# A change to a kernel

A Trainium2 kernel in raw Bass for eight cores. Each change is traced through the code before it is run; then its result is given, and at the end why.

## The inputs

From the reference program:

~~~python
D_MODEL = 1024
BATCH = 8
SEQ = 2048
DEPTH = 1
N_MEM = 256
EPS = 1e-6
MLA_HEADS = 8
MLA_NOPE = 64
MLA_ROPE = 32
MLA_V = 64
MLA_Q_RANK = 384
MLA_KV_RANK = 256
ROPE_THETA = 10000.0
Q_BLOCK = 128
GLA_HEADS = 4
GLA_DK = 64
GLA_DV = 128
GLA_GATE_RANK = 16
GLA_TAU = 16.0
GLA_CHUNK = 64
X_HEADS = 4
X_DH = 128
D_FF = 2816
N_BRANCH = 3
IN_WIDTHS = (MLA_Q_RANK, MLA_KV_RANK, MLA_ROPE,
             GLA_HEADS * GLA_DK, GLA_HEADS * GLA_DK, GLA_HEADS * GLA_DV, GLA_GATE_RANK, GLA_HEADS * GLA_DV,
             X_HEADS * X_DH,
             N_BRANCH * D_MODEL)
D_IN = (MLA_Q_RANK + MLA_KV_RANK + MLA_ROPE + 2 * GLA_HEADS * GLA_DK + 2 * GLA_HEADS * GLA_DV
        + GLA_GATE_RANK + X_HEADS * X_DH + N_BRANCH * D_MODEL)
kernel_name = "hybrid_mla_gla_xattn_macaron"
def setup_inputs(seed: int = 0) -> dict:
    key = jax.random.key(seed)
    ks = iter(jax.random.split(key, 40))
    L, D, F = DEPTH, D_MODEL, D_FF
    def w(shape, fan_in):
        return jax.random.normal(next(ks), shape, jnp.float32) * (fan_in ** -0.5)
    def gain(shape):
        return 1.0 + 0.05 * jax.random.normal(next(ks), shape, jnp.float32)
    def bias(shape, s=0.1):
        return s * jax.random.normal(next(ks), shape, jnp.float32)
    x = jax.random.normal(next(ks), (BATCH, SEQ, D), jnp.float32)
    mem = jax.random.normal(next(ks), (BATCH, N_MEM, D), jnp.float32)
    start = jax.random.randint(next(ks), (BATCH, 1), 0, 4096, dtype=jnp.int32)
    positions = (start + jnp.arange(SEQ, dtype=jnp.int32)[None, :]).astype(jnp.int32)
    return {
        "x": x, "mem": mem, "positions": positions,
        "ffn1_norm": gain((L, D)), "ffn1_wg": w((L, D, F), D), "ffn1_wu": w((L, D, F), D), "ffn1_wd": w((L, F, D), F),
        "mix_norm": gain((L, D)), "mem_norm": gain((L, D)),
        "w_in": w((L, D, D_IN), D), "gate_bias": bias((L, N_BRANCH, D)),
        "mla_q_norm": gain((L, MLA_Q_RANK)),
        "mla_w_uq": w((L, MLA_Q_RANK, MLA_HEADS * (MLA_NOPE + MLA_ROPE)), MLA_Q_RANK),
        "mla_kv_norm": gain((L, MLA_KV_RANK)),
        "mla_w_ukv": w((L, MLA_KV_RANK, MLA_HEADS * (MLA_NOPE + MLA_V)), MLA_KV_RANK),
        "mla_w_o": w((L, MLA_HEADS * MLA_V, D), MLA_HEADS * MLA_V),
        "gla_w_a2": w((L, GLA_GATE_RANK, GLA_HEADS * GLA_DK), GLA_GATE_RANK),
        "gla_b_a": bias((L, GLA_HEADS * GLA_DK)),
        "gla_o_norm": gain((L, GLA_DV)),
        "gla_w_o": w((L, GLA_HEADS * GLA_DV, D), GLA_HEADS * GLA_DV),
        "x_w_kv": w((L, D, 2 * X_HEADS * X_DH), D),
        "x_w_o": w((L, X_HEADS * X_DH, D), X_HEADS * X_DH),
        "w_out": w((L, D, D), D),
        "ffn2_norm": gain((L, D)), "ffn2_wg": w((L, D, F), D), "ffn2_wu": w((L, D, F), D), "ffn2_wd": w((L, F, D), F),
        "final_norm": gain((D,)),
    }
~~~

## The kernel

This version passes the check below. Parts that the changes do not touch are left out, as marked.

~~~python
import math
import numpy as np
import concourse.bass as bass
import concourse.mybir as mybir
from concourse.bass_utils import run_bass_kernel_spmd
F32 = mybir.dt.float32
BF16 = mybir.dt.bfloat16
I32 = mybir.dt.int32
AF = mybir.ActivationFunctionType
ALU = mybir.AluOpType
D = 1024
S = 2048
# ... lines 13 to 15 left out
TT = 512
NT = S // TT
ND = DFF // 128
# ... lines 19 to 29 left out
PARTS = ((0, 4), (4, 3), (7, 4), (11, 4), (15, 3), (18, 4))
WIDE = ((0, 6), (6, 6), (12, 6), (18, 4))
JOINT = {1: (0, 1, 2), 2: (2, 3)}
CLOSING = (0, 1, 2)
MZ_END = (3, 0, 1)
NRING = 7
def norm_steps(w, t):
    return [("sq", w, t, c) for c in range(8)] + [("on", w, t)] + [("nm", w, t, c) for c in range(8)]
def down_steps(f, s, t):
    return [("dn", f, s, c, t) for c in range(8)]
def joint(pace, f, side):
    for s in range(1, len(PARTS) - 1):
        base, ns = PARTS[s]
        for j in range(base, base + ns):
            for t in JOINT[f]:
                pace.put(("gu", f, j, t))
                for x in side[:1]:
                    pace.all(x)
                side = side[1:]
        for t in JOINT[f]:
            pace.all(down_steps(f, s, t))
    assert not side
def closing_runs(f, w, order):
    s = len(PARTS) - 1
    base, ns = PARTS[s]
    return ([("gu", f, j, t) for t in order for j in range(base, base + ns)], [x for t in order for x in down_steps(f, s, t)],
            [x for t in order for x in norm_steps(w, t)])
def wide_steps(f, t):
    o = []
    for s, (base, ns) in enumerate(WIDE):
        o += [("gx", f, j, t) for j in range(base, base + ns)]
# ... lines 61 to 82 stand in the diff
            + [("uk", t, j) for j in range(2)] + [("lo", t, "q")] + [("uk", t, j) for j in (2, 3)] + [("uv", t, i) for i in range(4)])
def query_steps(t, heads):
    return [("q", t, h) for h in heads]
def gates_steps(t):
    return ([("gv", t, 0), ("ga", t), ("gv", t, 1), ("gv", t, 2), ("ge", t), ("gv", t, 3)]
            + [("gq", t, p) for p in range(2)] + [("gk", t, p) for p in range(2)] + [("kt", t)])
def chunk_steps(t):
    o = [("cha", t, 0), ("chd", t, 0)]
    for i in range(4):
        o.append(("cho", t, i))
        if i < 3:
# ... lines 94 to 123 left out
def cost(step):
    k = step[0]
    if k in ("gu", "gw", "gx"):
        return 16
    if k in ("dn", "dx"):
        return (PARTS if k == "dn" else WIDE)[step[2]][1]
# ... lines 130 to 139 left out
    if k in ("on", "cha", "chd", "chn", "xs", "sc"):
# ... lines 141 to 144 left out
    if k == "dg":
        return (1, 1, 0.5)[step[3]]
    if k == "lo":
        return 1
    return 0
OPS = {"xa": "cS", "xr": "le", "xn": "L", "gu": "sL", "gw": "LsLL", "gx": "tLL", "dn": "L", "dx": "L", "sq": "cL", "on": "le", "nm": "L", "const": "L" * 14,
       "rope": "M" * 7, "rope1": "M" * 5, "rope2": "nS", "mq": "c", "mo": "le", "mn": "M" * 8, "mk": "c", "mv": "c",
       "tl": "MMMMMLLL", "q": "cL", "sc": "e", "nrm": "leL", "ga": "eellXX", "ge": "eeeeSS", "gq": "LL", "gk": "L", "kt": "L", "xq": "L",
       "cha": "L", "chd": "SSSS", "cho": "c", "chn": "leL", "xs": "e", "xv": "leL", "gr": "tLM", "out": "L", "dh": "Mc", "zr": "le",
       "zs": "M"}
# ... lines 155 to 162 stand in the diff
        return "cc" if by_act(step) else "LL"
    if k == "ls":
        return "ccL" if step[2] == "kv" else "ccLc"
    if k == "lo":
        return "leMM" if step[2] == "kv" else "leMMM"
    if k == "dg":
        return "eSS" if step[3] == 1 else "eS"
    if k == "mz":
        return "tL" if step[3] == 2 else "tLL"
    return OPS.get(k, "")
def needs(step):
    k, t, i = step[0], (*step, 0)[1], step[-1]
    if k == "pv":
        d = i - 4 * t
        return [("sc", *step[1:]) if d < 0 else ("dg", t, step[2], (0, 1, 2, 1)[d]), ("uv", t, 3)]
    if k in ("sc", "dg"):
        return [("q", t, step[2]), ("uk", t, step[2] // 2), ("tl", t), ("nm", "n", t - 1, 7) if t else ("nm", "u", CLOSING[-1], 7)]
    if k == "nrm":
        return [("pv", t, i, 4 * t + 2), ("q", t, 7)] + ([("mz", t - 1, *MZ_END)] if t else [("dn", 1, len(PARTS) - 1, 7, 2)])
# ... lines 182 to 188 stand in the diff
        return [("ls", t, i)]
    if k in ("uk", "uv"):
        return [("lo", t, "kv")]
    if k == "q":
        return [("lo", t, "q")]
    if k == "ga":
        return [("tl", t)]
    if k == "gu":
        if t == 2:
            return [("nm", "n", i, 7)] + ([("nm", "z", 1, 7)] if step[2] == 0 else [])
        return [("nm", "x", i, 7) if i >= 2 else ("xn", i, 7)]
    if k == "gx":
        before = {(1, 3): ("nm", "x", 3, 7), (2, 0): ("nm", "u", 3, 7), (2, 1): ("nm", "z", 0, 7)}[t, i]
# ... lines 202 to 208 stand in the diff
    if k == "kv":
        return [("nm", "u", t, 7)] + ([("out", t - 1, 7), ("nm", "n", t - 1, 3)] if t else []) + ([("gx", 2, ND - 1, 0)] if t == 3 else [])
    if k == "gv" and i == 0:
        return [("lo", t, "q")]
    if k == "xq":
        return [("kt", t)] + ([("xv", t, i - 2)] if i >= 2 else [])
    if k == "gq":
        return [("ge", t)]
    if k == "kt":
        return [("gk", t, 1)]
# ... lines 219 to 224 left out
    if k == "chn":
        return [("cho", t, i)] + ([("mz", t - 1, 3, 1, 1)] if t else [("dn", 1, len(PARTS) - 1, 7, 0)])
# ... lines 227 to 230 left out
    if k == "gr":
        return [("chn", t, 3), ("xv", t, 3), ("nm", "u", t, 7)]
    if k == "mz":
        return [[("nrm", t, 7), ("gr", t, 3)], [("gr", t, 3)], [("xv", t, 3), ("gr", t, 3)]][step[3]]
    if k == "out":
        return [("mz", t, 3, 0, 1)] + ([("dx", 1, len(WIDE) - 1, 7, 3)] if t == 3 else [])
    if k == "sq":
        w, t = step[1:3]
        full, wide = ("dn", len(PARTS) - 1), ("dx", len(WIDE) - 1)
        if w == "n":
            return [("out", t, i)]
        if w == "x":
            return []
        kind, last = wide if (w, t) in (("u", 3), ("z", 0), ("z", 1)) else full
        return [(kind, 1 if w == "u" else 2, last, i, t)]
# ... lines 246 to 251 stand in the diff
    if b[0] == "gu":
        return len(JOINT[b[1]])
    if b[0] == "dn":
        return 4 * len(JOINT[b[1]]) + (4 if b[1:3] == (2, len(PARTS) - 1) else 0)
    return USES[b[0]]
class Pace:
    def __init__(self):
        self.order, self.when = [], {}
        self.free = [0.0, 0.0, 0.0]
        self.table = {"ln"}
        self.squares = self.moved = 0.0
        self.turn = 0
# ... lines 264 to 266 left out
    def empty(self, b):
        return self.ready.get(self.held[b][1][0], NEVER) if b in self.held else 0.0
# ... lines 269 to 275 left out
            chosen[n] = b
            t = max(t, self.empty(b))
        return t, chosen
    def transfer(self, b, n, moved):
        if n < NRING:
            return moved, 0.0
        wide = from_f32(b)
        end = max(self.freed.get(self.loads[n - NRING], NEVER) if n - NRING < len(self.loads) else NEVER, moved) + (3.1 if wide else 1.6)
        return end, end + (2.8 if wide else 2.2)
    def begin(self, s):
# ... lines 286 to 291 stand in the diff
        n, moved = len(self.loads), self.moved
        for b in blocks(s):
            if b not in self.left:
                moved, landing = self.transfer(b, n, moved)
                t = max(t, landing)
                n += 1
        if cost(s) == 0:
            t = max(t, self.free[1 if operations(s).islower() or s[0] == "sq" else 2] - PATIENCE)
        return max(t, self.free[0])
    def rank(self, s, progress, main, i):
        seed = SEEDS[min(self.turn // SEGMENT, len(SEEDS) - 1)]
        a, b = ((seed * (self.turn * 31 + i * 7 + k) * 2654435761 >> 7) % 1024 / 1024 for k in (1, 2))
        wait = max(self.begin(s) - self.free[0], SLACK)
        return wait + WAIT_SHARE * a, progress + PROGRESS_SHARE * b * (seed > 0) - (LEAD if main else 0.0) - (0.0 if cost(s) else LIGHT), i
    def put(self, s):
# ... lines 307 to 325 left out
        for n, b in self.choose(s)[1].items():
            kind, end = tiles(s)[n]
            self.bank[s, n] = b, self.held.get(b, (None, None))[1]
# ... lines 329 to 338 left out
    def all(self, steps):
        for s in steps:
            self.put(s)
    def weave(self, *groups, until=None):
        runs = [(g, list(r)) for g, group in enumerate(groups) for r in group if r]
        total = [sum(max(cost(s), 0.1) for r in group for s in r) or 1.0 for group in groups]
        done, at = [0.0] * len(groups), [0] * len(runs)
        while True:
            left = [i for i, (_g, r) in enumerate(runs) if at[i] < len(r)]
            if not left or until is not None and not any(runs[i][0] == until for i in left):
                return [[x for i in left if runs[i][0] == g for x in runs[i][1][at[i]:]] for g in range(len(groups))]
            i = min(left, key=lambda i: self.rank(runs[i][1][at[i]], done[runs[i][0]] / total[runs[i][0]], runs[i][0] == until, i))
            g, r = runs[i]
            self.turn += 1
            self.put(r[at[i]])
            done[g] += max(cost(r[at[i]]), 0.1)
# ... lines 355 to 361 stand in the diff
PATIENCE = 5.0
LEAD = 0.2
LIGHT = 1.0
LIMITS = {"f": 8, "w": 4, "n": 2, "s": 3, "o": 2, "g": 2, "m": 8}
def mixer_steps(pace):
    low, gated, cross, att, merge, normed = [], [], [], [], [], []
    for t in range(NT):
        low += proj_steps(t) + query_steps(t, range(8))
        gated += gates_steps(t) + chunk_steps(t)
        cross += cross_steps(t)
        att += attention_steps(t)
        merge += merge_steps(t) + out_steps(t)
        normed += norm_steps("n", t)
# ... lines 375 to 380 stand in the diff
    low, gated, cross = ([x for x in r if x not in gone] for r in (low, gated, cross))
    pace.weave([n + att], [low, gated, cross], [merge[:-2], normed[:-17]], [fill, closed])
    pace.weave([merge[-2:], normed[-17:]], [[("gu", 2, j, 2) for j in range(4)]])
def ffn2_steps(pace):
    pace.weave([[("gu", 2, j, 3) for j in range(4)]], [[x for t in JOINT[2] for x in down_steps(2, 0, t)]])
    joint(pace, 2, [])
    g, d, n = closing_runs(2, "z", JOINT[2])
    pace.weave([g], [n[:9]], [d[:8]])
    o = [("zl",)]
    for h in range(2):
# ... lines 391 to 399 left out
    pace.all(o)
def plan():
    pace = Pace()
    ffn1_steps(pace)
    mixer_steps(pace)
    ffn2_steps(pace)
    return pace
def by_act(step):
    k, t = step[0], step[1]
    if k == "uk":
        return t == 0 or step[2] % 2 == 0
    if k in ("uv", "gv", "kv"):
        return t < 2 or (k == "gv" and step[2] % 2 == 0)
    return False
# ... lines 414 to 420 stand in the diff
        return {"act": ("l", "r")}
    if k == "xn":
        return {"dve": ("n",)}
    if k == "gw":
        return {"pe": ("g", "u"), "act": ("silu",), "dve": ("s", "m", "a")}
    if k == "gu":
        return {"pe": ("g", "u"), "act": ("silu",), "dve": ("a",)}
    if k == "gx":
        return {"pe": ("g", "u"), "act": ("tanh",), "dve": ("m", "a")}
    if k in ("dn", "dx"):
# ... lines 431 to 433 left out
    if k == "on":
        return {"pe": ("o",), "act": ("l", "r")}
    if k == "nm":
        return {"dve": ("o",)}
    if k == "const":
        return {"dve": tuple(f"c{i}" for i in range(20))}
    if k == "rope":
# ... lines 441 to 445 left out
    if k == "mq":
        return {"act": ("q",)}
    if k == "mo":
        return {"pe": ("o",), "act": ("l", "r")}
    if k == "mn":
        return {"dve": tuple(f"n{c}" for c in range(8))}
    if k in ("mk", "mv"):
# ... lines 453 to 473 left out
    if k == "ga":
        return {"pe": ("p0", "p1"), "act": ("x0", "x1", "l0", "l1"), "dve": ("s0", "s1")}
# ... lines 476 to 512 left out
def tiles(step):
    k = step[0]
    if k == "xo" and step[2] == 0:
        return {"n": ("n", (("xr", step[1]), "l"))}
    if k == "gu":
        return {"g": ("f", (step, "silu")), "u": ("f", (step, "a"))}
    if k == "gw":
        return {"g": ("f", (step, "s")), "u": ("f", (step, "m"))}
    if k == "gx":
        return {"g": ("w", (step, "m")), "u": ("w", (step, "a"))}
    if k in ("dn", "dx"):
        return {"y": ("f" if k == "dn" else "w", (step, "h"))}
    if k in ("on", "mo"):
        return {"o": ("n", (step, "l"))}
    if k in ("mk", "mv", "kv", "uv", "gv", "kt", "xq", "xs"):
# ... lines 528 to 540 left out
    if k == "ga":
        return {"p0": ("m", (step, "x0")), "p1": ("m", (step, "x1"))}
# ... lines 543 to 567 left out
def blocks(step):
    k = step[0]
    if k == "gu":
        return [("gu", step[1], step[2])]
    if k == "gw":
        return [("gu", 1, step[1])]
    if k == "dn":
        return [("dn", step[1], step[2], step[3] // 4)]
    if k == "gx":
        return [("gx", *step[1:])]
    if k == "dx":
        return [("dx", step[1], step[2], step[4], step[3] // 2)]
    if k == "dh":
        return [("dn", 2, len(PARTS) - 1, step[2] // 4)]
    if k == "mk":
        return [("xw", step[1] // 2)]
    if k == "mv":
# ... lines 585 to 606 left out
def from_f32(block):
    return block[0] in ("gu", "dn", "xw", "gx", "dx") or block[1] == 0
# ... lines 609 to 632 left out
GU = [_s for _s in ORDER if _s[0] in ("gu", "gw", "gx")]
# ... lines 634 to 640 left out
PART_OF = {j: (s, base, ns) for s, (base, ns) in enumerate(PARTS) for j in range(base, base + ns)}
class Lane:
# ... lines 643 to 645 left out
    def wait_ge(self, sem, count):
        if count > self.seen.get(sem.name, 0):
            self.seen[sem.name] = count
            self.engine.wait_ge(sem, count)
def build_program():
# ... lines 651 to 659 left out
    def semaphore(name):
        return enter(nc.semaphore(name))
    x_d = din("x", [NT, 128, 8 * TT])
    mem_d = din("memt", [4, 128, 512])
# ... lines 664 to 682 left out
    qh = sb("qh", [128, 8, TT], BF16)
    ring = [sb(f"ring{i}", [128, 2048], BF16) for i in range(NRING)]
    X = [sb(f"X{i}", [128, TT], F32) for i in range(9)]
    M = sb("M", [128, 4, TT], F32)
# ... lines 687 to 707 left out
    PE, ACT, DVE = done["pe"], done["act"], done["dve"]
# ... lines 709 to 713 left out
    mem_in = semaphore("mem_in")
    pos_in = [semaphore(f"pos_in{t}") for t in range(NT)]
    slot_in = {q: [semaphore(f"{q}_slot_in{i}") for i in range(NRING)] for q in ("pool", "sp")}
# ... lines 717 to 756 left out
    def res_at(t, c):
        if t in (1, 2):
            return M[:, c, :] if c < 4 else X[5][:] if c == 4 else P[:, c - 5, :]
        return h_at(2, t, c)
    def xr_at(t, c):
        return half(M[:, c // 2, :], c % 2) if t == 0 else qh[:, c, :]
# ... lines 763 to 767 left out
    def kvq_at(t, i):
        return M[:, i - 1, :] if i else qh[:, 0:2, :].rearrange("p a n -> p (a n)").bitcast(F32)
# ... lines 770 to 786 left out
    def k_at(pr):
        return half(M[:, 0, :], pr)
    def kt_at(i):
        return bf(M[:, 1, :])[:, i * 256:(i + 1) * 256]
    def v_at(i):
        return half(M[:, 2 + i // 2, :], i % 2)
# ... lines 793 to 811 left out
    def ps(step, name):
        return psum[:, BANK[step, name], :]
    def after(name, step):
        engine, count = AT[step, name]
        return done[engine], count
    def empty(step, name):
        return (done[EMPTY[step, name][0]], EMPTY[step, name][1]) if EMPTY[step, name] else (PE, 0)
    def landed(block):
        return slot_in["pool" if from_f32(block) else "sp"][PLACE[block] % NRING], 16 * NTH[block]
    def weights(block, n, k):
        return ring[PLACE[block] % NRING][:, 0:n].rearrange("p (a b) -> p a b", a=k)
    def normed(f, t, k):
        if f == 2:
            return after("o", ("nm", "n", t, k))
        return after("n", ("xn", t, k)) if t < 2 else after("o", ("nm", "x", t, k))
    def u_there(t, k):
        return after("o", ("nm", "u", t, k)) if t < 3 else (u3_in, 16)
    def down_weights(f, s, c):
        base, ns = PARTS[s]
        w = ring[PLACE["dn", f, s, c // 4] % NRING][:, 0:512 * ns].rearrange("p (q j n) -> p q j n", q=2, j=ns)
        return [w[:, (c // 2) % 2, j, (c % 2) * 128:(c % 2 + 1) * 128] for j in range(ns)]
    def wide_weights(f, part, t, c):
        base, ns = WIDE[part]
        w = ring[PLACE["dx", f, part, t, c // 2] % NRING][:, 0:256 * ns].rearrange("p (j n) -> p j n", j=ns)
        return [w[:, j, c % 2 * 128:(c % 2 + 1) * 128] for j in range(ns)]
    def tensor(pe, e):
# ... lines 838 to 842 left out
        for s in ORDER:
            k = s[0]
            if k == "xo":
# ... lines 846 to 849 left out
                pe.wait_ge(*after("q", ("xa", t, c)))
                e.matmul(ps(("xo", t, 0), "n"), lhsT=ones[:], rhs=half(P[:, c // 2 % 2, :], c % 2), start=c == 0,
                         stop=c == 7).then_inc(PE, 1)
            elif k in ("gw", "gu", "gx"):
                f, j, t = (1, *s[1:]) if k == "gw" else s[1:]
# ... lines 855 to 857 left out
                for o, name in ((0, "g"), (8, "u")):
                    pe.wait_ge(*empty(s, name))
                    for c in range(8):
                        if k == "gw":
                            pe.wait_ge(*after("x", ("xa", t, c)))
                            source = xr_at(t, c)
                        else:
                            pe.wait_ge(*normed(f, t, c))
                            source = xn_at(t, c) if f == 1 else n2_at(t, c)
                        i = e.matmul(ps(s, name), lhsT=w[:, o + c, :], rhs=source, start=c == 0, stop=c == 7)
                    i.then_inc(PE, 1)
            elif k == "dn":
                f, part, c, t = s[1:]
                base, ns = PARTS[part]
                pe.wait_ge(*landed(("dn", f, part, c // 4)))
# ... lines 873 to 880 stand in the diff
                f, part, c, t = s[1:]
                base, ns = WIDE[part]
                pe.wait_ge(*landed(blocks(s)[0]))
                pe.wait_ge(*empty(s, "y"))
                w = wide_weights(f, part, t, c)
                for j in range(ns):
                    pe.wait_ge(*after("a", ("gx", f, base + j, t)))
                    i = e.matmul(ps(s, "y"), lhsT=w[j], rhs=a_at(f, t, j), start=j == 0, stop=j == ns - 1)
                i.then_inc(PE, 1)
            elif k == "on":
# ... lines 891 to 893 left out
            elif k == "mo":
                pe.wait_ge(*empty(s, "o"))
                for n in range(8):
                    pe.wait_ge(*after("q", ("mq", n // 2)))
# ... lines 898 to 900 left out
            elif k == "mk":
# ... lines 902 to 905 left out
                pe.wait_ge(*after("n7", ("mn",)))
                project(ps(s, "p")[:, 0:NMEM], w, h % 2 * 128, mt_at, 8).then_inc(PE, 1)
            elif k == "mv":
# ... lines 909 to 1076 left out
            elif k == "dh":
                h, c = s[1:]
                part = len(PARTS) - 1
                base, ns = PARTS[part]
                w = down_weights(2, part, c)
                pe.wait_ge(*landed(("dn", 2, part, c // 4)))
                pe.wait_ge(*empty(s, "y"))
                for j in range(ns):
                    pe.wait_ge(*after("a", ("gu", 2, base + j, 3)))
                    i = e.matmul(ps(s, "y")[:, h * 256:h * 256 + 256], lhsT=w[j], rhs=a_at(2, 3, j)[:, h * 256:h * 256 + 256], start=j == 0, stop=j == ns - 1)
# ... lines 1087 to 1095 left out
    def scalar(act, e):
        def inverse_root(s, out, source):
            e.activation(out=out, in_=source, func=AF.Ln, bias=eps_c).then_inc(ACT, 1)
            act.wait_ge(*after("l", s))
            e.activation(out=out, in_=out, func=AF.Exp, scale=-0.5).then_inc(ACT, 1)
        def silu_free(s):
# ... lines 1102 to 1104 left out
            if s in NORM_BEFORE:
                act.wait_ge(*after("o", ("nm", *NORM_BEFORE[s], 7)))
        act.wait_ge(setup, 1)
        e.activation(out=hv[:, 27:28], in_=eps_c, func=AF.Ln)
        for s in ORDER:
            k = s[0]
            if "act" in finishes(s):
                act.wait_ge(ACT, BEFORE[s]["act"] - 2)
            if k == "xa":
                t, c = s[1:]
                act.wait_ge(x_in[t][c // 2], 16)
                if t or c >= 4:
                    act.wait_ge(*after("o", ("xo", t, c - 4) if c >= 4 else ("xo", t - 1, c + 4)))
# ... lines 1118 to 1124 stand in the diff
            elif k == "gu":
                act.wait_ge(*after("g", s))
                silu_free(s)
                e.activation(out=silu_at(s), in_=ps(s, "g"), func=AF.Silu).then_inc(ACT, 1)
            elif k == "gx":
                act.wait_ge(*after("g", s))
                silu_free(s)
                e.activation(out=silu_at(s), in_=ps(s, "g"), func=AF.Tanh, scale=0.5).then_inc(ACT, 1)
            elif k == "sq":
                w, t, c = s[1:]
# ... lines 1135 to 1140 stand in the diff
                else:
                    act.wait_ge(*landed_sum(w, t, c))
                if c >= 2:
                    act.wait_ge(*after("s", ("sq", w, t, max(c - 2, 1))))
                elif (w, t) in SQ_BEFORE:
                    act.wait_ge(*after("o", ("nm", *SQ_BEFORE[w, t], 7)))
                if w == "n":
                    act.wait_ge(*after("s", ("mz", t, *MZ_END)))
                if (w, t) in FILL_NORMS:
                    act.wait_ge(*after("a", GU_BEFORE[w, t]))
                e.activation(out=turns[c % 2], in_=source, func=AF.Square, scale=D ** -0.5).then_inc(ACT, 1)
            elif k == "on":
                act.wait_ge(*after("o", s))
                inverse_root(s, norm_places(*s[1:])[2], ps(s, "o"))
            elif k == "rope2":
                act.wait_ge(*after("a11", ("rope1", s[1])))
                e.activation(out=table(s[1], 0, 64), in_=X[5][table_rows(s[1]):table_rows(s[1]) + 64, :], func=AF.Sin).then_inc(ACT, 1)
# ... lines 1158 to 1164 stand in the diff
                e.activation(out=X[8][:, 0:256], in_=ps(s, "o")[:, 0:256], func=AF.Ln, bias=eps_c).then_inc(ACT, 1)
                act.wait_ge(*after("l", s))
                e.activation(out=X[8][:, 0:256], in_=X[8][:, 0:256], func=AF.Exp, scale=-0.5).then_inc(ACT, 1)
            elif k == "mk":
                act.wait_ge(*after("p", s))
                e.activation(out=kxT[:, s[1], :], in_=ps(s, "p")[:, 0:NMEM], func=AF.Copy).then_inc(ACT, 1)
            elif k == "mv":
                act.wait_ge(*after("p", s))
                e.activation(out=vx[:, s[2], s[1] * 256:(s[1] + 1) * 256], in_=ps(s, "p")[:, 0:256], func=AF.Copy).then_inc(ACT, 1)
            elif k == "kv" and by_act(s):
                act.wait_ge(*after("p", s))
                act.wait_ge(*kvq_free(s[1], s[2]))
                if s[1] >= 2 and s[2]:
                    act.wait_ge(*after("o", ("nm", "n", s[1] - 1, s[2] - 1)))
                    act.wait_ge(res_out[s[2] - 1], 16 * (s[1] - 1))
                e.activation(out=kvq_at(s[1], s[2]), in_=ps(s, "p"), func=AF.Copy).then_inc(ACT, 1)
            elif k == "ls":
                t, w = s[1:]
                names = {"kv": (3, 4), "q": (0, 1, 2)}[w]
                for i, name in zip(names, "abc"):
# ... lines 1185 to 1190 left out
                    elif t:
                        act.wait_ge(*after("p", ("chn", t - 1, 3)))
                        if t >= 2:
                            act.wait_ge(*after("o", ("nm", "n", t - 1, 4)))
# ... lines 1195 to 1197 left out
            elif k == "lo":
# ... lines 1199 to 1204 left out
                else:
                    act.wait_ge(*after("n7", ("mn",)))
                inverse_root(s, X[4][:], ps(s, "o"))
# ... lines 1208 to 1214 left out
            elif k == "uv" and by_act(s):
                t, i = s[1:]
                act.wait_ge(*after("p", s))
                if t:
                    act.wait_ge(spilled[2], 64)
                    act.wait_ge(*after("o", ("nm", "u", 2, 7)))
# ... lines 1221 to 1224 left out
            elif k in ("sc", "dg"):
# ... lines 1226 to 1229 left out
                else:
                    act.wait_ge(*after("o", ("nm", "u", CLOSING[-1], 7)))
                if t >= 2:
                    act.wait_ge(*after("o", ("nm", "n", t - 1, 7)))
# ... lines 1234 to 1278 left out
            elif k == "chn":
# ... lines 1280 to 1285 left out
                inverse_root(s, X[6][:], ps(s, "p"))
# ... lines 1287 to 1323 left out
            elif k == "zr":
                h = s[1]
                act.wait_ge(*after("o", ("zo", h, 7)))
                inverse_root(s, X[4 + h][:, 0:256], ps(("zo", h, 0), "n")[:, 0:256])
    def vector(dve, e):
# ... lines 1329 to 1340 left out
        e.memset(ones[:], 1.0)
        e.memset(one_c, 1.0)
        for i in range(2):
            e.memset(gU[i][:], 0.0)
            e.memset(gS[0][i][:], 0.0)
        e.memset(va[:, 0:4, :, 1, :], 1.0)
        e.memset(eps_c, EPS).then_inc(setup, 1)
        for s in ORDER:
            k = s[0]
            if "dve" in finishes(s):
# ... lines 1351 to 1356 stand in the diff
            elif k == "xn":
                t, c = s[1:]
                dve.wait_ge(*after("r", ("xr", t)))
                scaled(xn_at(t, c), h_at(1, t, c), V_F1 + c, X[4 + t][:]).then_inc(DVE, 1)
            elif k == "gw":
                j, t = s[1:]
                th, r = silu_at(s), X[4 + t][:]
                if TURN[s] >= 2:
                    dve.wait_ge(*after("a", GU[TURN[s] - 2]))
                dve.wait_ge(*after("g", s))
                dve.wait_ge(*after("r", ("xr", t)))
# ... lines 1368 to 1373 left out
            elif k == "gu":
# ... lines 1375 to 1378 left out
            elif k == "gx":
# ... lines 1380 to 1385 left out
            elif k == "dn":
                f, part, c, t = s[1:]
                h = h_at(f, t, c)
                dve.wait_ge(*after("y", s))
                if part:
                    dve.wait_ge(*after("h", ("dn", f, part - 1, c, t)))
# ... lines 1392 to 1394 left out
            elif k == "dx":
                f, part, c, t = s[1:]
                h = h_at(f, t, c)
                dve.wait_ge(*after("y", s))
                if part:
                    dve.wait_ge(*after("h", ("dx", f, part - 1, c, t)))
# ... lines 1401 to 1405 left out
            elif k == "sq":
                w, t, c = s[1:]
                turns, total, _ = norm_places(w, t)
                if c == 0:
                    continue
                dve.wait_ge(*after("a", s))
                if c == 1:
                    tt(total, turns[0], turns[1], ALU.add).then_inc(DVE, 1)
                    continue
                dve.wait_ge(*after("s", ("sq", w, t, c - 1)))
# ... lines 1416 to 1422 stand in the diff
                    dve.wait_ge(*after("p", ("mz", t, *MZ_END)))
                scaled(norm_to(w, t, c), norm_from(w, t, c), norm_gain[w] + c, norm_places(w, t)[2]).then_inc(DVE, 1)
            elif k == "const":
                n = 0
                def step(i):
                    nonlocal n
                    i.then_inc(DVE, 1)
                    dve.wait_ge(*after(f"c{n}", s))
# ... lines 1431 to 1437 stand in the diff
                        step(tt(w32, w32, part, ALU.subtract))
                    if i:
                        step(stt(wa2[:], part, vcol(V_SEL + i), wa2[:], ALU.mult, ALU.add))
                    else:
                        step(ts(wa2[:], part, vcol(V_SEL), None, ALU.mult))
                step(ts(hv[:, 0:24], vecs[:, V_GB:V_GB + 24], 0.5, None, ALU.mult))
                step(ts(hv[:, 24:25], vcol(V_ON), 0.5, None, ALU.mult))
                step(ts(hv[:, 25:27], vecs[:, V_BA:V_BA + 2], -1.0, None, ALU.mult))
                for i in range(2):
                    for o in range(2):
# ... lines 1448 to 1450 left out
            elif k in ("rope", "rope1"):
# ... lines 1452 to 1462 left out
                if k == "rope1":
# ... lines 1464 to 1468 left out
                    continue
# ... lines 1470 to 1483 left out
            elif k == "mn":
                dve.wait_ge(*after("r", ("mo",)))
                for c in range(8):
                    scaled(mt_at(c), M[:, c // 2, (c % 2) * 256:(c % 2 + 1) * 256], V_MEM + c, X[8][:, 0:256]).then_inc(DVE, 1)
            elif k == "kv" and not by_act(s):
                dve.wait_ge(*after("p", s))
                dve.wait_ge(*kvq_free(s[1], s[2]))
                if s[1] >= 2 and s[2]:
                    dve.wait_ge(*after("o", ("nm", "n", s[1] - 1, s[2] - 1)))
# ... lines 1493 to 1547 left out
            elif k == "nrm":
# ... lines 1549 to 1553 left out
                else:
                    dve.wait_ge(*after("y", ("dn", 1, len(PARTS) - 1, 7, 2)))
# ... lines 1556 to 1581 left out
            elif k == "kt":
                dve.wait_ge(*after("p", s))
                copy(bf(M[:, 1, :]), bf(ps(s, "p"))).then_inc(DVE, 1)
# ... lines 1585 to 1600 left out
            elif k == "chn":
# ... lines 1602 to 1605 left out
                else:
                    dve.wait_ge(*after("y", ("dn", 1, len(PARTS) - 1, 7, 0)))
# ... lines 1608 to 1613 left out
            elif k == "xv":
# ... lines 1615 to 1619 left out
                else:
                    dve.wait_ge(*after("y", ("dn", 1, len(PARTS) - 1, 7, 1)))
# ... lines 1622 to 1646 left out
            elif k == "out":
# ... lines 1648 to 1651 left out
                elif t == 0:
                    dve.wait_ge(*after("h", ("dn", 1, len(PARTS) - 1, c, 0)))
                else:
                    dve.wait_ge(*after("h", ("dx", 1, len(WIDE) - 1, c, 3)))
                stt(res_at(t, c), ps(s, "p"), 0.5, res_at(t, c), ALU.mult, ALU.add).then_inc(DVE, 1)
            elif k == "dh":
                h, c = s[1:]
                part = len(PARTS) - 1
                dst = h_at(2, 3, c)[:, h * 256:h * 256 + 256]
                dve.wait_ge(*after("y", s))
                dve.wait_ge(*after("h", ("dn", 2, part - 1, c, 3)))
# ... lines 1663 to 1668 left out
    def ring_load(lane, e, block, out, source):
# ... lines 1670 to 1673 left out
        e.dma_start(out=out, in_=source).then_inc(slot_in["pool" if from_f32(block) else "sp"][n % NRING], 16)
    def sync(sp, e):
# ... lines 1676 to 1683 left out
        e.dma_start(out=vecs[:], in_=vecs_d).then_inc(vecs_in, 16)
        sp.wait_ge(*landed(LOADS[0]))
        for i in range(4):
            x_load(1, i)
        sp.wait_ge(*landed(LOADS[2]))
        for i in range(4):
            x_load(2, i)
        for s in ORDER:
            for block in LOAD_AFTER.get(s, ()):
                if not from_f32(block):
# ... lines 1694 to 1707 stand in the diff
            if s[:3] == ("nm", "x", 3) and s[3] < 4:
                sp.wait_ge(*after("o", s))
                x3_load(s[3] + 12)
            for t in range(NT):
                if s == (("const",), ("const",), ("rope2", 0), ("rope2", 1))[t]:
                    sp.wait_ge(*after("c19", s) if t < 2 else after("sin", s))
                    e.dma_start(out=X[4].bitcast(I32)[table_rows(t):table_rows(t) + 64, :],
                                in_=pos_d[:, t * TT:(t + 1) * TT]).then_inc(pos_in[t], 16)
            if s == ("nm", "u", 1, 7):
                sp.wait_ge(*after("o", s))
                sp.wait_ge(spilled[1], 64)
                for i in range(4):
                    x_load(3, i)
            if s[:2] == ("nm", "z") and s[3] % 2:
                t, c = s[2], s[3] - 1
                sp.wait_ge(*after("o", s))
                e.dma_start(out=out_d[t][:, c * TT:(c + 2) * TT].rearrange("p (c n) -> p c n", c=2),
                            in_=h_pair(2, t, c)).then_inc(stored, 16)
            if s[0] == "zs" and s[2] % 4 == 3:
                h, c = s[1], s[2] - 3
                sp.wait_ge(*after("o", s))
                e.dma_start(out=out_d[3].rearrange("p (c n) -> p c n", c=8)[:, c:c + 4, h * 256:(h + 1) * 256],
                            in_=hS[:, 1, c:c + 4, h * 256:(h + 1) * 256]).then_inc(stored, 16)
        sp.wait_ge(stored, 16 * 16)
    def gpsimd(pool, e):
        def f32_load(block):
            slot = ring[PLACE[block] % NRING]
            if block[0] in ("gu", "gx"):
# ... lines 1736 to 1741 left out
            elif block[0] == "dx":
                f, part, _t, q = block[1:]
                base, ns = WIDE[part]
                ring_load(pool, e, block, slot[:, 0:256 * ns], dn_d[f][q, :, base * 256:(base + ns) * 256])
            else:
                f, part, half_ = block[1:]
                base, ns = PARTS[part]
                ring_load(pool, e, block, slot[:, 0:512 * ns].rearrange("p (q n) -> p q n", q=2),
                          dn_d[f][2 * half_:2 * half_ + 2, :, base * 256:(base + ns) * 256].rearrange("q p n -> p q n"))
        todo = list(range(NMB))
        def convert():
            for b in todo[:1]:
                cols = next(c for (i, c) in MB.values() if i == b)
                e.dma_start(out=wb_d[b][:, 0:cols], in_=wm_d[b][:, 0:cols]).then_inc(converted, 16)
            del todo[:1]
# ... lines 1757 to 1763 stand in the diff
                e.dma_start(out=utri[:], in_=utri_d).then_inc(small_in, 16)
                e.dma_start(out=ident[:], in_=ident_d).then_inc(small_in, 16)
                e.dma_start(out=smask[:], in_=smask_d).then_inc(small_in, 16)
            f32_load(block)
            if n >= 9:
                convert()
            if n >= 14 and n % 2:
                convert()
        def krope(t):
            pool.wait_ge(*after("kr", ("tl", t)))
# ... lines 1774 to 1782 left out
        for s in ORDER:
            for block in LOAD_AFTER.get(s, ()):
                if from_f32(block) and block not in first:
                    f32_load(block)
                    if block[0] in ("gx", "dx"):
                        convert()
            if s[:3] == ("dn", 1, len(PARTS) - 1) and s[3] % 2 and s[4]:
# ... lines 1790 to 1793 left out
            if s == ("gr", 0, 0):
                pool.wait_ge(spilled[2], 64)
                pool.wait_ge(*after("o", ("nm", "u", 2, 7)))
# ... lines 1797 to 1815 left out
            if s == later(("gx", 2, ND - 1, 0), ("nm", "u", 3, 7)):
                pool.wait_ge(*after("u", ("gx", 2, ND - 1, 0)))
                pool.wait_ge(*after("o", ("nm", "u", 3, 7)))
                e.dma_start(out=nt[:, 0], in_=B[:, :, 3 * TT:4 * TT]).then_inc(u3_in, 16)
            for t in (1, 2):
                if s == later(("nm", "z", t - 1, 7), ("sq", "n", t, 7)):
# ... lines 1822 to 1829 left out
    def squares_free(t):
        return after("o", ("on", "n", t - 1)) if t else after("o", ("nm", "x", 3, 7))
    def landed_sum(w, t, c):
# ... lines 1833 to 1835 left out
        return after("h", ("dx", f, len(WIDE) - 1, c, t) if (w, t) in FILL_NORMS else ("dn", f, len(PARTS) - 1, c, t))
# ... lines 1837 to 1845 left out
    return nc
TWO_PI = 2.0 * math.pi
C1 = 6.28125
C2 = TWO_PI - C1
MZ = {t: [s for s in ORDER if s[0] == "mz" and s[1] == t] for t in range(NT)}
FILL_NORMS = (("u", 3), ("z", 0), ("z", 1))
AT_POSITION = {s: i for i, s in enumerate(ORDER)}
GU_BEFORE = {x: max((g for g in GU if AT_POSITION[g] < AT_POSITION["sq", *x, 0]), key=AT_POSITION.get) for x in FILL_NORMS}
NORM_BEFORE = {}
for _g in GU:
# ... lines 1856 to 1862 stand in the diff
LOAD_AFTER = {}
_last = {}
for _s in ORDER:
    for _b in blocks(_s):
        _last[_b] = _s
for _i, _b in enumerate(LOADS):
    if _i >= NRING:
        LOAD_AFTER.setdefault(_last[LOADS[_i - NRING]], []).append(_b)
def _prep_shared(inp):
    f32 = np.float32
# ... lines 1873 to 1904 left out
    def ffn_w(a, b, c):
        wg, wu, wd = g(a)[0], g(b)[0], g(c)[0]
        gu = np.empty((ND, 128, 2048), f32)
        for i in range(ND):
            sl = slice(i * 128, (i + 1) * 128)
            gu[i, :, 0:1024], gu[i, :, 1024:2048] = tiled(wg[:, sl]), tiled(wu[:, sl])
        dn = np.stack([tiled(wd[:, q * 256:(q + 1) * 256]) for q in range(4)])
        return gu, dn
# ... lines 1913 to 1975 left out
~~~

## The check

Each version is built for the chip and then run in the instruction-level simulator with its race detector on. The run must end, and the outputs must be finite and agree with the reference within bounds. A version can fail by a data race, a semaphore race, a deadlock, NaN or inf, wrong values, a read of memory that it has not written, or a refusal by the build. The simulator fills memory that was never written with NaN and refuses most reads of bytes that still belong to an earlier tile.

## Change 1, to the kernel above

~~~diff
--- before.py
+++ after.py
@@ -61,22 +61,29 @@
         o += [("dx", f, s, c, t) for c in range(8)]
     return o
 def ffn1_steps(pace):
-    x1 = []
+    ns = PARTS[0][1]
     for c in range(8):
         pace.all([("xa", 0, c), ("xo", 0, c)])
-        x1 += [("xa", 1, c), ("xo", 1, c)]
-    pace.all([("xr", 0), ("gw", 0, 0), ("gw", 1, 0)] + [("xn", 0, c) for c in range(8)] + [("gw", 2, 0)])
-    pace.all(x1 + [("xr", 1), ("gw", 0, 1), ("gw", 1, 1)] + [("xn", 1, c) for c in range(8)] + [("gw", 2, 1)])
-    down = [x for t in JOINT[1] for x in down_steps(1, 0, t)]
-    pace.weave([[("gu", 1, 3, 0), ("gu", 1, 3, 1)] + [("gu", 1, j, 2) for j in range(4)]], [norm_steps("x", 2)], [down])
+    pace.all([("xr", 0)] + [("gw", j, 0) for j in range(3)])
+    for c in range(8):
+        pace.all([("xa", 1, c), ("xo", 1, c)])
+    pace.all([("xr", 1), ("gw", 3, 0)])
+    x2 = [[("xa", 2, c), ("xo", 2, c)] for c in range(8)]
+    n, d = [[("xn", t, c) for c in range(8)] for t in range(2)], [down_steps(1, 0, t) for t in range(2)]
+    for x in [[("gw", 0, 1), ("gw", 1, 1)], *x2[0:4], [("gw", 2, 1)], *x2[4:8], [("xr", 2), ("gw", 3, 1)], n[0][0:4],
+              [("nm", "x", 2, c) for c in range(8)], d[0][0:4], [("gu", 1, 0, 2)]]:
+        pace.all(x)
+    pace.weave([[("gu", 1, j, 2) for j in range(1, ns)]], [n[0][4:8] + d[0][4:8] + n[1] + d[1]])
+    pace.all(down_steps(1, 0, 2))
     joint(pace, 1, side_steps())
 def side_steps():
     x3 = norm_steps("x", 3)
     rope = [[[("rope", t)], [("rope1", t)], [("rope2", t)]] for t in range(NT)]
-    o = [[("const",)], [], x3[0:2], x3[2:4], [], [], x3[4:6], x3[6:8], x3[8:9], *rope[0], x3[9:11], x3[11:13], *rope[1], x3[13:15], x3[15:17]]
-    o += [[("mq", i)] for i in range(4)] + [[("mo",)], [], [("mn",)], []]
-    o += [[("mk", h)] for h in range(4)] + [[("mv", a, b)] for a in range(2) for b in range(2)]
-    return o + rope[2] + rope[3]
+    o = [[("const",)], [], *rope[0], *rope[1]]
+    o += [[("mq", i), ("mq", i + 1)] for i in (0, 2)] + [[("mo",)], [], [("mn",)], []]
+    o += [[("mk", h), ("mk", h + 1)] for h in (0, 2)] + [[("mv", a, b) for b in range(2)] for a in range(2)]
+    o += [x for c in range(8) for x in ([x3[c]], [])[:1 + c % 2]]
+    return o + [[x3[8]], x3[9:11], x3[11:13], x3[13:15], x3[15:17]] + rope[2] + rope[3]
 def proj_steps(t):
     return ([("kv", t, 3), ("kv", t, 4), ("ls", t, "kv"), ("tl", t), ("kv", t, 0), ("kv", t, 1), ("lo", t, "kv"), ("kv", t, 2),
              ("ls", t, "q")]
@@ -155,8 +162,12 @@
 LENGTH = {"S": 0.25, "M": 0.45, "L": 0.69, "X": 1.3}
 TABLES = {"e": {"exp", "ln"}, "l": {"ln"}, "t": {"exp", "silu"}, "s": {"silu"}, "n": {"silu"}}
 COLUMN, ACT_OP, TABLE_LOAD = 0.2155, 0.62, 1.3
+def root_step(w, t):
+    return ("xr", t) if (w, t) == ("x", 2) else ("on", w, t)
 def operations(step):
     k = step[0]
+    if k == "xa":
+        return "cS" if step[1] < 2 else "c"
     if k in ("kv", "uv", "gv"):
         return "c" if by_act(step) else "L"
     if k == "uk":
@@ -182,7 +193,7 @@
     if k == "on":
         return [("sq", *step[1:], 7)]
     if k == "nm":
-        return [("on", *step[1:3])]
+        return [root_step(*step[1:3])]
     if k == "ls":
         return [("kv", t, 4)] + ([("nm", "n", t - 1, 3)] if t else []) if i == "kv" else [("kv", t, 2)] + ([("nm", "n", t - 1, 4)] if t else [])
     if k == "lo":
@@ -202,7 +213,8 @@
         return [("nm", "x" if t == 1 else "n", i, 7), before]
     if k in ("dn", "dx"):
         base, ns = (PARTS if k == "dn" else WIDE)[step[2]]
-        return [("gu" if k == "dn" else "gx", t, base + ns - 1, i)] + ({("dx", 1, 3): [("nm", "u", 1, 7)], ("dx", 2, 1): [("nm", "z", 0, 7), ("nm", "n", 1, 7)],
+        s0 = k == "dn" and t == 1 and step[2] == 0 and i < 2
+        return [("gw", 3, i) if s0 else ("gu" if k == "dn" else "gx", t, base + ns - 1, i)] + ({("dx", 1, 3): [("nm", "u", 1, 7)], ("dx", 2, 1): [("nm", "z", 0, 7), ("nm", "n", 1, 7)],
                                                                                                  ("dn", 2, 2): [("nm", "z", 1, 7)]}.get((k, t, i), []))
     if k == "ge":
         return [("ga", t), ("lo", t, "q")]
@@ -246,6 +258,7 @@
     return []
 DELAY = {("dx", 1, 0, 0, 3): (("nm", "u", 1, 7), 12.0), ("dx", 2, 0, 0, 1): (("nm", "z", 0, 7), 14.0),
          ("dn", 2, 0, 0, 2): (("nm", "z", 1, 7), 14.0), ("kv", 3, 3): (("gx", 2, ND - 1, 0), 6.0)}
+ARRIVAL = {("xa", 0): 8.0, ("gw", 0, 0): 13.0, ("xa", 1): 25.0, ("xa", 2): 40.0}
 NEVER = 1e9
 USES = {"xw": 2, "cq": 2, "ukv": 8, "uq": 4, "gv": 4, "gq": 2, "gk": 2, "xq": 2, "gr": 2, "gz": 2, "wo": 2, "wout": 2, "gx": 1, "dx": 2}
 def uses(b):
@@ -286,6 +299,7 @@
         t = self.choose(s)[0]
         for n in needs(s):
             t = max(t, self.ready.get(n, NEVER))
+        t = max(t, ARRIVAL.get(s[:3], 0.0))
         if s in DELAY:
             n, after = DELAY[s]
             t = max(t, self.ready.get(n, NEVER) + after)
@@ -355,7 +369,7 @@
             at[i] += 1
 SLACK = 0.1
 SEGMENT = 40
-SEEDS = (725, 812, 0, 433, 157, 950, 727, 214, 0, 649, 881, 961, 568, 0,
+SEEDS = (0, 812, 0, 433, 157, 950, 727, 214, 0, 649, 881, 961, 568, 0,
           0, 0, 0, 0, 231, 0, 0, 0, 0, 0, 0, 0, 0, 0, 0, 0, 0, 283, 163, 446, 527, 0, 794, 659, 0)
 WAIT_SHARE = 0.6
 PROGRESS_SHARE = 0.1
@@ -375,6 +389,7 @@
     fill = wide_steps(1, 3) + wide_steps(2, 0) + wide_steps(2, 1)
     closed = norm_steps("u", 3) + norm_steps("z", 0) + norm_steps("z", 1)
     g, d, n = closing_runs(1, "u", CLOSING)
+    pace.turn = 47
     first = [r[:m] for r, m in ((low, 28), (gated, 11), (cross, 8))]
     _, n, _, own = pace.weave([g], [n], [d], first, until=2)
     gone = set(pace.order)
@@ -414,7 +429,7 @@
 def finishes(step):
     k = step[0]
     if k == "xa":
-        return {"act": ("q",), "dve": ("x",)}
+        return {"act": ("q",), "dve": ("x",)} if step[1] < 2 else {"act": ("q",)}
     if k == "xo":
         return {"pe": ("o",)}
     if k == "xr":
@@ -873,8 +888,7 @@
                 pe.wait_ge(*empty(s, "y"))
                 w = down_weights(f, part, c)
                 for j in range(ns):
-                    pe.wait_ge(*after("a", ("gw" if f == 1 and t < 2 and base + j < 3 else "gu",
-                                            *(() if f == 1 and t < 2 and base + j < 3 else (f,)), base + j, t)))
+                    pe.wait_ge(*after("a", ("gw", j, t) if f == 1 and t < 2 and not part else ("gu", f, base + j, t)))
                     i = e.matmul(ps(s, "y"), lhsT=w[j], rhs=a_at(f, t, j), start=j == 0, stop=j == ns - 1)
                 i.then_inc(PE, 1)
             elif k == "dx":
@@ -1118,7 +1132,7 @@
                 e.activation(out=half(P[:, c // 2 % 2, :], c % 2), in_=h_at(1, t, c), func=AF.Square, scale=D ** -0.5).then_inc(ACT, 1)
             elif k == "xr":
                 act.wait_ge(*after("o", ("xo", s[1], 7)))
-                inverse_root(s, X[4 + s[1]][:], ps(("xo", s[1], 0), "n"))
+                inverse_root(s, X[(4, 5, 8)[s[1]]][:], ps(("xo", s[1], 0), "n"))
             elif k == "gw":
                 act.wait_ge(*after("s", s))
                 e.activation(out=silu_at(s), in_=silu_at(s), func=AF.Silu).then_inc(ACT, 1)
@@ -1135,6 +1149,7 @@
                 turns = norm_places(w, t)[0]
                 source = norm_from(w, t, c)
                 if (w, t) == ("x", 3):
+                    act.wait_ge(*after("n7", ("mn",)))
                     act.wait_ge(xs_in[c % 4], 16 * (1 + c // 4))
                 elif w == "x":
                     act.wait_ge(x_in[t][c // 2], 16)
@@ -1158,7 +1173,7 @@
             elif k == "mq":
                 i = s[1]
                 act.wait_ge(mem_in, 64)
-                act.wait_ge(*after("o", ("nm", "x", 3, 7)))
+                act.wait_ge(*after("o", ("nm", "x", 2, 7)))
                 e.activation(out=half(X[6 + i // 2][:], i % 2), in_=M[:, i, :], func=AF.Square, scale=D ** -0.5).then_inc(ACT, 1)
             elif k == "mo":
                 act.wait_ge(*after("o", s))
@@ -1351,6 +1366,8 @@
                 dve.wait_ge(DVE, BEFORE[s]["dve"] - 2)
             if k == "xa":
                 t, c = s[1:]
+                if t == 2:
+                    continue
                 dve.wait_ge(x_in[t][c // 2], 16)
                 dve.wait_ge(vecs_in, 16)
                 ts(xr_at(t, c), h_at(1, t, c), vcol(V_F1 + c), None, ALU.mult).then_inc(DVE, 1)
@@ -1416,7 +1433,7 @@
                 tt(whole_sum(w, t) if c == 7 else total, total, turns[c % 2], ALU.add).then_inc(DVE, 1)
             elif k == "nm":
                 w, t, c = s[1:]
-                dve.wait_ge(*after("r", ("on", w, t)))
+                dve.wait_ge(*after("r", root_step(w, t)))
                 if (w, t) == ("x", 3):
                     dve.wait_ge(xs_in[c % 4], 16 * (3 + c // 4))
                 if w == "n":
@@ -1431,7 +1448,7 @@
                     n += 1
                 w32, part = X[4][:, 0:256], half(X[5][:], 0)[:, 0:256]
                 dve.wait_ge(wa2_in, 16)
-                dve.wait_ge(*after("a", ("gw", 2, 1)))
+                dve.wait_ge(*after("a", ("gw", 3, 1)))
                 for i in range(3):
                     step(copy(part, w32))
                     if i < 2:
@@ -1694,14 +1711,16 @@
                     sp.wait_ge(converted, 16 * NMB)
                     b, n = MB[block[0], block[2]]
                     ring_load(sp, e, block, ring[PLACE[block] % NRING][:, 0:n], wb_d[b][:, 0:n])
-            if s == ("gw", 2, 1):
-                sp.wait_ge(*after("a", s))
+            if s == ("xn", 1, 7):
+                sp.wait_ge(*after("n", ("xn", 0, 7)))
+                sp.wait_ge(*after("a", ("gw", 3, 1)))
                 e.dma_start(out=X[4][:, 0:256], in_=wa2_d).then_inc(wa2_in, 16)
+            if s == ("const",):
+                for i in range(4):
+                    e.dma_start(out=M[:, i, :], in_=mem_d[i]).then_inc(mem_in, 16)
+            if s == ("mo",):
                 for c in range(4):
                     x3_load(c)
-            if s == ("on", "x", 3):
-                for i in range(4):
-                    e.dma_start(out=M[:, i, :], in_=mem_d[i]).then_inc(mem_in, 16)
             if s[:3] == ("sq", "x", 3):
                 sp.wait_ge(*after("a", s))
                 x3_load(s[3] + 4)
@@ -1757,7 +1776,7 @@
         pool.wait_ge(x_in[0][1], 16)
         first = [b for b in LOADS if b[0] == "xw" or b[:2] in (("gu", 1), ("dn", 1))]
         for n, block in enumerate(first):
-            if n == 3:
+            if n == 4:
                 pool.wait_ge(x_in[1][2], 16)
             if n == 6:
                 pool.wait_ge(x_in[2][3], 16)
@@ -1856,7 +1875,7 @@
     _n = [x for x in FILL_NORMS if AT_POSITION["nm", *x, 7] < AT_POSITION[_g]]
     if _n:
         NORM_BEFORE[_g] = max(_n, key=lambda x: AT_POSITION["nm", *x, 7])
-SQ_BEFORE = {("x", 3): ("x", 2)} | {("u", a): ("u", b) for a, b in zip(CLOSING[1:], CLOSING)}
+SQ_BEFORE = {("u", a): ("u", b) for a, b in zip(CLOSING[1:], CLOSING)}
 WIDE_OF = {j: base for base, ns in WIDE for j in range(base, base + ns)}
 def later(a, b):
     return max(a, b, key=AT_POSITION.get)
~~~

### Trace

1. The hunks, in order.
 - `ffn1_steps`, `side_steps`: token tiles 0 and 1 run four `gw` each, tile 2 gets its root from `xa`/`xo`/`xr`, `xn` moves after the `gw` steps, and the memory path precedes `x3`.
 - `root_step`, `operations`, `needs`, `ARRIVAL`, `SEEDS`, `pace.turn`: planning only.
 - `finishes("xa")`: no DVE result for tile 2.
 - `dn` on PE: waits on `gw` for all of part 0.
 - `xr`: tile 2 writes X[8].
 - ACT: `sq x 3` waits for `mn`; `mq` waits for `nm x 2`.
 - DVE: `xa` skips tile 2; `nm` waits on `root_step`; `const` waits for `gw 3 1`.
 - SP: wa2, M and the `x3` loads move.
 - Pool: n == 3 becomes 4. `SQ_BEFORE` loses `x 3`.

2. Does the side list fit? `joint` walks parts 1 to 4, that is index ranges with 3+4+4+3 = 14 j and 3 tiles, so 42 places. The list has const and an empty entry (2), rope 0 and 1 (6), mq 2, mo, empty, mn, empty (14 so far), mk 2, mv 2 (18), sq 12 (30), on and nm 5 (35), rope 2 and 3 (41). 41 is within 42, so `assert not side` holds.

3. Are block use counts still met? Block `("gu",1,3)` serves gw 3 0, gw 3 1 and gu 1 3 2: three, equal to `len(JOINT[1])`. Each part-0 dn block serves 4 × 3 = 12. Both match.

4. `down_steps` for part 0: `("gw", j, t) if f == 1 and t < 2 and not part`. Base is 0, so j is 0..3, and all eight steps gw 0..3 for t 0, 1 are planned. For t = 2 the names are gu 1 0..3 2, also planned. Every name exists. `needs` uses gw 3 for parts 0 with i < 2, which agrees.

5. Can `dn` overwrite h before `xn` has read it? `xn` reads `h_at(1,t,c)` and `dn` adds into it, both on DVE. The order is xn 0 0..3, nm x 2, dn 0..3 t 0, then xn 0 4..7, dn 4..7, xn 1, dn t 1. Each reader is at least four DVE steps ahead, and `dve.wait_ge(DVE, BEFORE[s]["dve"] - 2)` keeps completion close behind. For tile 2, gu 1 0 2 waits on all eight `nm x 2`, and dn waits on gu. The order holds.

6. Tile 2 squares. ACT `xa` 2 c waits x_in[2][c//2]; for c < 4 it waits xo 1 c+4, for c ≥ 4 xo 2 c-4. The slot is `half(P[:, c // 2 % 2, :], c % 2)`, four slots: c = 0 reuses that of xo 1 4, c = 7 that of xo 2 3. PE waits `q` and accumulates c = 0..7 in the bank of ("xo",2,0). `tiles` frees it on ("xr",2) "l". DVE continues before any increment, matching `finishes`. The squared scale D ** -0.5 matches that in `sq`.

7. Is X[8] what `nm x 2` reads? It reads `norm_places("x",2)[2]`, whose definition is left out. The printed waits fit X[8]: `mo` writes X[8], and the passing `mq` waited `nm x 3 7` ahead of it. This stays an inference.

8. `nm` without x_in on DVE: it waits `r` of xr 2, which follows xo 2 7, xa 2 7 and the x_in waits on ACT. The load is ordered transitively.

9. wa2 into X[4][:, 0:256]. Readers of X[4] are xn 0 and gw j 0. SP waits `n` of xn 0 7 and `a` of gw 3 1, which follows gw 3 0 on DVE. X[5] is read by xn 1, now after gw 3 1, and `const` writes it through `part`. Between them DVE runs dn 1 0 c 1 and more, and the count wait covers xn 1 7. Closed.

10. M is loaded at `("const",)` with no wait of its own. Old contents are xr_at(0, c), read on PE by gw 0..3 of tile 0. SP has already waited gw 3 1 "a" at xn 1 7, an earlier step. PE matmuls complete in program order, so gw 3 0 has finished reading. mem_in reaches 4 × 16 = 64, the count `mq` waits for.

11. `x3_load` at `("mo",)` is also bare. Its destination is left out; the passing code had mem going into M at `on x 3` while staging was still in use, so staging is not M. If the staging were qh, the buffer of xr_at(1, c), SP's gw 3 1 wait would cover the `gw` reads of it. Counts: slot c%4 gets loads c, c+4, c+8, c+12, giving 16, 32, 48, 64. `sq` wants 16·(1+c//4), `nm` wants 16·(3+c//4): consistent. Whether `mt_at` touches the staging cannot be seen.

12. Does `mq` collide in X[6], X[7] now? `sq x 2` no longer exists, and `sq x 3` comes later. rope 0 and 1 precede `mq` on ACT, where rope2 waits `a11` of rope1, so even rope temporaries there would be finished.

13. Does `sq x 3` lose order by leaving `SQ_BEFORE`? It waits `n7` of `mn`, which follows `r` of mo, so reads of X[6], X[7] by mo and of X[8] by mn are done. DVE had run nm x 2 well before mn. All mk and mv ACT steps, each waiting PE `p`, precede `sq x 3` in ORDER, so PE reads of `mt_at` are behind it too. That closes with two orders rather than one.

14. Deadlock? Every engine follows ORDER, and mn is placed before x3. Pool n == 4 waits x_in[1][2], loaded by SP after LOADS[0]; n == 6 waits x_in[2][3], loaded after LOADS[2]. Both blocks are issued at n < 4, if LOADS starts with the gu blocks as the steps order them. No cycle appears.

15. `ARRIVAL.get(s[:3])`: a step ("xa",0,c) gives a three-tuple that never equals ("xa",0), so only ("gw",0,0) matches. It steers timing estimates only. `SEEDS` and `pace.turn` likewise only permute ready work, and semaphore counts are derived from the order.

16. No fault follows from the printed lines. The riskiest new accesses are the bare M and x3 loads on SP, closed by `sp.wait_ge(*after("a", ("gw", 3, 1)))` for M and, if it is qh, for the `gw` reads of the staging. What remains is the hidden `norm_places`, `mt_at` and the staging address. The forecast is a pass; a data race is the likeliest alternative.

Verdict before the run: it passes the check (chance of passing: 77 in 100).

### Result

The version passed the check. It also gave the right result on a Trainium2 chip.

## Why change 1 passed

A near version failed with a data race:

~~~text
RaceCondition: Single-core race (core 0)
READ(qh) without proper synchronization with prior op WRITE(qh) which is DVE instruction #43, but this READ is only synchronized with DVE instructions through #40.
Prior Instruction I-12902 : DVE TensorScalarPtr out=[dt.bfloat16@qh_set:[[4096, 128], [1, 512]]] in=[dt.float32@va_set+2048:[[6144, 128], [1, 512]], dt.float32@vecs_s_set:[[78, 128], [1, 1]]] op0=AluOpType.mult reverse0=False op1=AluOpType.bypass reverse1=False apply_transpose=False is_tensor_scalar_addr=False is_scalar_tensor_tensor=False is_tensor_tensor_scan=False negate_second_output=False  update:S[dve_done]++1
[cut]
~~~

From that version to this one:

~~~diff
--- before.py
+++ after.py
@@ -1367,4 +1367,6 @@
             if k == "xa":
                 t, c = s[1:]
+                if t == 2:
+                    continue
                 dve.wait_ge(x_in[t][c // 2], 16)
                 dve.wait_ge(vecs_in, 16)
~~~

The easiest place to break was the reuse of the `xa` step for tile 2. The DVE branch ends in `ts(xr_at(t, c), ...).then_inc(DVE, 1)`, and `xr_at` gives `qh[:, c, :]` for every tile but 0. A tile-2 pass through it would write over the tile-1 operands in qh, which PE still reads in `gw` 2 1 and 3 1, because x2[0:4] is planned between `gw` 1 1 and `gw` 2 1. It would also raise DVE eight times that `finishes`, with act only for tile 2, does not count.

`if t == 2: continue` prevents both; the near version differs only in lacking it. Its message fits: the write starts at qh with no offset, so c = 0. Eight memsets, then 8 `xa` 0, 9 for three `gw`, 8 `xa` 1, 3 for `gw` 3 0 and 6 for two `gw` make 42 DVE instructions, taking three per `gw` from `finishes`. `xa` 2 0 is then #43. The reader is cut off; likely it is a tile-1 `gw` matmul. The deciding rule, that a read must be ordered after the latest write of its bytes, comes from the message. The version also gave the right result on the chip.

The trace in hindsight. The trace reached the pass, and step 6 was the deciding one: it noted that "DVE continues before any increment, matching `finishes`". It gave only the count as the reason. The overwriting of qh, which the near version's message reports, was not considered there, although step 11 names qh as the buffer of xr_at(1, c). Step 16 ranked the bare M and x3 loads as riskiest instead. The list in step 1 is loose, since it files `root_step` under "planning only" while its own DVE entry has `nm` wait on `root_step`, in emitted code. Steps 7 and 11 rested on left-out definitions (`norm_places`, the x3 destination) and step 14 on an assumed order of LOADS; the clean run found no fault there in this version, without showing those lines.

To carry over. When a planned step is reused for a new tile, check on every engine what its branch writes and increments: whether the address helper sends the new tile to a buffer still being read, and whether the declared finishes match the increments.
